# A change to a kernel

A Trainium2 kernel in Tile. Each change is traced through the code before it is run; then its result is given, and at the end why.

## The inputs

From the reference program:

~~~python
D_MODEL = 1024
BATCH = 1
SEQ = 1024
DEPTH = 1
GRID_W = 64
CTX_LEN = 256
N_MIXERS = 3
NORM_EPS = 1e-6
MOD_CHUNKS = 6
SHORT_CONV_WIDTH = 4
SHORT_CONV_PAD = (2, 1)
LRU_WIDTH = 1280
LRU_BLOCKS = 10
LRU_BLOCK = LRU_WIDTH // LRU_BLOCKS
RG_C = 8.0
HGRN_HEAD_DIM = 128
HGRN_HEADS = D_MODEL // HGRN_HEAD_DIM
HGRN_CHUNK = 32
SSD_INNER = 2 * D_MODEL
SSD_HEAD_DIM = 64
SSD_HEADS = SSD_INNER // SSD_HEAD_DIM
SSD_GROUPS = 8
SSD_HPG = SSD_HEADS // SSD_GROUPS
SSD_STATE = 128
SSD_BC = SSD_GROUPS * SSD_STATE
SSD_CONV_DIM = SSD_INNER + 2 * SSD_BC
SSD_CHUNK = 64
FFN_HIDDEN = 2816
FFN_CONV = 3
kernel_name = 'hybrid_rglru_hgrn2_ssd_convffn_dit'
~~~

The reference program's inputs, by name, type and shape:

~~~text
x: float32 [1, 1024, 1024]
c: float32 [1, 1024]
ctx: float32 [1, 256, 1024]
c_ctx: float32 [1024]
mod_w: float32 [1, 1024, 6144]
mod_b: float32 [1, 6144]
ffn_w_up: float32 [1, 1024, 5632]
ffn_conv_w: float32 [1, 3, 3, 5632]
ffn_conv_b: float32 [1, 5632]
ffn_w_down: float32 [1, 2816, 1024]
lru_w_in: float32 [1, 1024, 2560]
lru_conv_w: float32 [1, 4, 1280]
lru_conv_b: float32 [1, 1280]
lru_gate_w: float32 [1, 2, 2, 10, 128, 128]
lru_gate_b: float32 [1, 2, 2, 10, 128]
lru_lambda: float32 [1, 2, 1280]
lru_w_out: float32 [1, 1280, 1024]
hgrn_lb_logits: float32 [1, 2, 1024]
hgrn_w_in: float32 [0, 1024, 5120]
hgrn_norm_w: float32 [0, 128]
hgrn_w_out: float32 [0, 1024, 1024]
ssd_w_in: float32 [0, 1024, 6208]
ssd_conv_w: float32 [0, 4, 4096]
ssd_conv_b: float32 [0, 4096]
ssd_dt_bias: float32 [0, 2, 32]
ssd_a_log: float32 [0, 2, 32]
ssd_d: float32 [0, 32]
ssd_norm_w: float32 [0, 2048]
ssd_w_out: float32 [0, 2048, 1024]
final_norm_w: float32 [1024]
~~~

## The kernel

This version passes the check below.

~~~python
import itertools
from contextlib import ExitStack
import numpy as np
import concourse.bacc as bacc
import concourse.bass as bass
import concourse.tile as tile
from concourse import mybir
from concourse.masks import make_identity
from concourse._compat import with_exitstack
F32 = mybir.dt.float32
F32R = mybir.dt.float32r
AF = mybir.ActivationFunctionType
ALU = mybir.AluOpType
ENG = mybir.EngineType
PSUM = bass.MemoryType.PSUM
NOSYNC = mybir.DependencyInfo(mybir.DependencyClass.NoSync, mybir.DependencyReason.DATA)
P = 128
D = 1024
KD = D // P
CTX = 256
LAT = 1024
NTOK = CTX + LAT
LRU = 1280
NCH = LRU // P
FH = 2816
NF = FH // P
EPS = 1e-6
GW = 64
ROWS = LAT // GW
CHUNKS = ((0, 512), (512, 512), (1024, 256))
ON_PE = {(k, 0) for k in range(8)} | {(0, 1), (1, 1), (2, 1), (7, 1)}
PE_GAPS = {(3, 1): ((0, 0),), (4, 0): ((0, 1),), (4, 1): ((1, 0),)}
PE_NEXT = ((1, 1), (2, 0), (2, 1))
PE_STEPS = ((3, 0), (4, 0), (5, 0), (6, 0), (7, 0), (7, 1))
HF_DVE = {5, 6, 7}
REP = 16
XSPLIT = ((0, 512), (512, 1024), (1024, NTOK))
XLO_POOL = set()
HS_POOL = 0
MRAW = 5
GROUPS = tuple((j, j + 1) for j in range(0, NF, 2))
DOWN_LAST = {40: 3, 41: 1, 42: 2, 43: 3}
ON_ACT = {(9, 0), (9, 1)}
GL_POOL = set(range(2, 20))
C_CW = 0
C_CB = C_CW + 4 * NCH
C_GB = C_CB + NCH
C_LAM = C_GB + 4 * NCH
C_FW = C_LAM + 2 * NCH
C_FB = C_FW + 9 * 2 * NF
C_MB = C_FB + 2 * NF
C_C = C_MB + 6 * KD
NPAR = C_C + 2 * KD
@with_exitstack
def tile_kernel(ctx: ExitStack, tc: tile.TileContext, x, cx, par, mod_b, mod1, mod2, wyx, gw, w_out, w_up, w_down, fw, out):
    nc = tc.nc
    V, S, G, T = nc.vector, nc.scalar, nc.gpsimd, nc.tensor
    act = S.activation
    load = nc.sync.dma_start
    last = [None]
    def ordered(ins):
        if last[0] is not None:
            tc.add_manual_dep(ins.ins, last[0], NOSYNC, reason="table sets")
        last[0] = ins.ins.name
        return ins
    def pool(name, bufs=1, side=None, **kw):
        return tc.alloc_tile_pool(name=name, bufs=bufs, side=side, reuse_waits="tile", **kw)
    def lo_part(eng, lo, src, hi):
        eng.tensor_tensor(lo, src, hi.bitcast(F32), op=ALU.subtract)
    def mm(o, w, r, start, stop):
        T.matmul(o, w, r, start=start, stop=stop)
    const = ctx.enter_context(tc.tile_pool(name="const", bufs=1))
    ident = const.tile([P, P], F32, name="ident")
    make_identity(nc, ident)
    ones = const.tile([P, P], F32, name="ones")
    V.memset(ones, 1.0)
    ones_r = const.tile([P, P], F32R, name="ones_r")
    V.tensor_copy(ones_r, ones)
    pr = const.tile([P, NPAR], F32, name="pr")
    load(pr, par)
    silu_c = const.tile([P, KD, 2], F32, name="silu_c")
    V.tensor_scalar(pr[:, C_MB + KD:C_MB + 2 * KD], pr[:, C_MB + KD:C_MB + 2 * KD], 1.0, None, op0=ALU.add)
    md1 = const.tile([P, KD, 2, 2], F32, name="md1")
    eps = const.tile([P, 1], F32, name="eps")
    V.memset(eps, EPS)
    meps = const.tile([P, 1], F32, name="meps")
    V.memset(meps, -0.5 * EPS)
    stat = const.tile([P, 4, 26], F32, name="stat")
    def rstd_est(ss, nv, rs, src, junk):
        if src is not None:
            act(junk, src, AF.Square, accum_out=ss, scale=D ** -0.5)
        ordered(act(rs, ss, AF.Abs_reciprocal_sqrt, bias=eps))
        act(nv, ss, AF.Identity, bias=meps, scale=-0.5)
    def rstd_step(nv, rs, t):
        V.scalar_tensor_tensor(t, rs, rs, nv, op0=ALU.mult, op1=ALU.mult)
        V.scalar_tensor_tensor(rs, t, 1.5, rs, op0=ALU.add, op1=ALU.mult)
    dr = ctx.enter_context(tc.tile_pool(name="dr", bufs=1, space=bass.MemoryType.DRAM))
    gp = pool("gp", side="right")
    g1 = gp.tile([P, D], F32, name="g1")
    g2 = gp.tile([P, D], F32, name="g2")
    rp = pool("rp", side="right")
    sh2 = rp.tile([P, D], F32, name="sh2")
    sc2 = rp.tile([P, D], F32, name="sc2")
    hp = pool("h", side="right")
    hh, hl = {}, {}
    def h_tile(d, k, name):
        d[k] = hp.tile([P, NTOK], F32R, tag=f"{name}{k}", name=f"{name}{k}")
    def h_place(name):
        return hp.tile([P, NTOK], F32, tag=name, name="ld")[:, :D]
    wp = pool("w")
    ps_x = pool("ps_x", side="right", space=PSUM)
    ps_b = pool("ps_b", bufs=5, space=PSUM)
    def bank():
        return ps_b.tile([P, 512], F32, tag="pb", name="pb")
    def split(raw, lo_eng):
        wh = wp.tile([P, KD, P], F32R, tag="wh", name="wh", bufs=3)
        wl = wp.tile([P, KD, P], F32R, tag="wl", name="wl", bufs=3)
        S.copy(wh, raw)
        lo_part(lo_eng, wl, raw, wh)
        return wh, wl
    def load_weight(n):
        raw = wp.tile([P, KD, P], F32, tag="raw", name="raw", bufs=2)
        load(raw, wyx[n].rearrange("p (k m) -> p k m", k=KD))
        return raw
    def weight(n, lo_eng):
        return split(load_weight(n), lo_eng)
    def k_high(outs, spans, w, k):
        for i, ws in enumerate(w):
            for o, (a, n) in zip(outs, spans):
                mm(o, ws[:, k], hh[k][:, a:a + n], k == 0 and i == 0, False)
    def k_low(outs, spans, w, k):
        for o, (a, n) in zip(outs, spans):
            mm(o, w[0][:, k], hl[k][:, a:a + n], False, k == KD - 1)
    def k_step(outs, spans, w, k):
        wh, wl = w
        for o, (a, n) in zip(outs, spans):
            mm(o, wh[:, k], hh[k][:, a:a + n], k == 0, False)
            mm(o, wh[:, k], hl[k][:, a:a + n], False, False)
        for o, (a, n) in zip(outs, spans):
            mm(o, wl[:, k], hh[k][:, a:a + n], False, k == KD - 1)
    YS = ((CTX, 512), (CTX + 512, 512))
    def x_outs():
        xp = ps_x.tile([P, 1536], F32, tag="xp", name="xp")
        return xp, [xp[:, a:a + n] for a, n in CHUNKS]
    p0 = pool("p0")
    xT = p0.tile([P, KD, NTOK], F32, name="xT")
    def head_load(place, src):
        t = p0.tile([P, D], F32, tag="ld", name="ld", bufs=8) if place is None else h_place(place)
        load(t, src)
        return t
    def x_load(i):
        return head_load({8: "hh7", 9: "hh6"}.get(i), cx[i * P:(i + 1) * P] if i < 2 else x[(i - 2) * P:(i - 1) * P])
    def mod_load(k, s):
        mr[k, s] = head_load(None if s else f"hl{k}", mod1[k, :, s * D:(s + 1) * D])
    def mod_b1(k, s):
        return pr[:, C_MB + s * KD + k:C_MB + s * KD + k + 1]
    def mod_pe(k, s):
        i = 2 * k + s
        pm = pm_all[:, 2 * REP * i:2 * REP * (i + 1)]
        for kk in range(KD):
            mm(pm.rearrange("p (r v) -> p r v", v=2), mr[k, s][:, kk * P:(kk + 1) * P], silu_c[:, kk].unsqueeze(1).to_broadcast([P, REP, 2]), kk == 0, kk == KD - 1)
        pms[k, s] = pm
    def mod_dve(k, s):
        for v, row in enumerate((sh2, sc2)):
            V.scalar_tensor_tensor(junk, mr[k, s], 1.0, row, op0=ALU.mult, op1=ALU.mult, accum_out=md1[:, k, s, v:v + 1])
        V.tensor_scalar(md1[:, k, s], md1[:, k, s], mod_b1(k, s), None, op0=ALU.add)
    def modulate(k):
        for s in range(2):
            if (k, s) in ON_PE:
                act(md1[:, k, s], pms.pop((k, s))[:, :2], AF.Identity, bias=mod_b1(k, s))
        hf = xT[:, k]
        for v, t in ((1, slice(0, CTX)), (0, slice(CTX, NTOK))):
            shift, scale = (md1[:, k, s, v:v + 1] for s in range(2))
            if k in HF_DVE:
                V.tensor_scalar(hf[:, t], hf[:, t], scale, shift, op0=ALU.mult, op1=ALU.add)
            else:
                act(hf[:, t], hf[:, t], AF.Identity, bias=shift, scale=scale)
        if k:
            h_tile(hh, k, "hh")
        last[0] = S.copy(hh[k], hf).ins.name
    def low(k):
        h_tile(hl, k, "hl")
        lo_part(V, hl[k], xT[:, k], hh[k])
    def evac(p):
        for j, pts in zip((2 * p, 2 * p + 1), tps.pop(p)):
            for q, pt in enumerate(pts):
                o, pv = xT[:, 4 * q:4 * q + 4, j * P:(j + 1) * P], pt.rearrange("p (a b) -> p a b", a=4)
                (V.tensor_copy if j % 2 or q else S.copy)(o, pv)
                yield
    mr, pms, tps = {}, {}, {}
    with tc.manual_schedule(engines={ENG.PE, ENG.DVE, ENG.Activation}):
        act(silu_c, pr[:, C_C:].rearrange("p (t k) -> p k t", t=2), AF.Silu)
        act(stat[:, 0, :1], eps, AF.Abs_reciprocal_sqrt)
        xts = [x_load(j) for j in range(NTOK // P)]
        w_x = load_weight(NCH)
        mod_load(0, 0)
        h_tile(hh, 0, "hh")
        bp, _ = x_outs()
        bcs = [bp[:, :512], bp[:, 512:1024], bp[:, 1024:], bank()]
        for i, pb in enumerate(bcs):
            v, q = divmod(i, 2)
            for k in range(4):
                dg = xT[:, i, k * P:(k + 1) * P]
                V.tensor_scalar(dg, ident, silu_c[:, 4 * q + k, v:v + 1], None, op0=ALU.mult)
                mm(pb[:, k * P:(k + 1) * P], ones, dg, True, True)
        pm_all = bank()
        for p in range(5):
            ev = evac(p - 1) if p else iter(())
            ss, nv, rs, tm = (stat[:, j, 2 * p:2 * p + 2] for j in range(4))
            for j in range(2):
                act(hh[0][:, :D], xts[2 * p + j], AF.Square, accum_out=ss[:, j:j + 1], scale=D ** -0.5)
            ordered(act(rs, ss, AF.Abs_reciprocal_sqrt, bias=eps))
            next(ev, None)
            V.tensor_scalar(nv, ss, -0.5, -0.5 * EPS, op0=ALU.mult, op1=ALU.add)
            V.tensor_tensor(tm, rs, rs, op=ALU.mult)
            V.tensor_tensor(tm, tm, nv, op=ALU.mult)
            V.scalar_tensor_tensor(rs, tm, 1.5, rs, op0=ALU.add, op1=ALU.mult)
            tps[p] = []
            for a in range(2):
                j = 2 * p + a
                for block in PE_GAPS.get((p, a), ()):
                    mod_pe(*block)
                xt = xts[j]
                if a:
                    G.tensor_tensor(xt, xt, rs[:, a:a + 1].to_broadcast([P, D]), op=ALU.mult)
                else:
                    V.tensor_scalar(xt, xt, rs[:, a:a + 1], None, op0=ALU.mult)
                pts = [bank(), bank()]
                for k in range(KD):
                    T.transpose(pts[k // 4][:, k % 4 * P:(k % 4 + 1) * P], xt[:, k * P:(k + 1) * P], ident)
                tps[p].append(pts)
                if j < KD:
                    mod_load(j, 1)
                if j + 1 < KD:
                    mod_load(j + 1, 0)
                next(ev, None)
            for _ in ev:
                pass
            if p == 1:
                for i, pb in enumerate(bcs):
                    (S.copy if i < 2 else V.tensor_copy)((sh2, sc2)[i // 2][:, i % 2 * 512:i % 2 * 512 + 512], pb)
        w_y = load_weight(0)
        junk = h_place("hh7")
        w_x = split(w_x, V)
        for _ in evac(4):
            pass
        for block in PE_NEXT:
            mod_pe(*block)
        blocks = iter(PE_STEPS)
        sums = iter([(k, s) for k in range(KD) for s in range(2) if (k, s) not in ON_PE])
        def mod_next():
            block = next(sums, None)
            if block:
                mod_dve(*block)
        mod_next()
        modulate(0)
        low(0)
        xp, xo0 = x_outs()
        y0 = [bank(), bank()]
        ks = iter(range(KD))
        def y_step(n):
            for k in itertools.islice(ks, n):
                k_step(y0[:1], YS[:1], w_y, k)
        for k in range(KD):
            if k + 1 < KD:
                modulate(k + 1)
            mod_next()
            if k == 4:
                w_y = split(w_y, V)
            if k + 1 < KD:
                low(k + 1)
            k_high(xo0, CHUNKS, w_x, k)
            block = next(blocks, None)
            if block:
                mod_pe(*block)
            else:
                y_step(2)
            k_low(xo0, CHUNKS, w_x, k)
        y_step(KD)
        for k in range(KD):
            k_step(y0[1:], YS[1:], w_y, k)
    p0.release()
    gwp = pool("gwp")
    wk = pool("wk")
    mp = pool("mp")
    def mod_steps():
        for n, c in mods:
            acc = mp.tile([P, 512], F32, tag="macc", name="macc")
            G.memset(acc, 0.0)
            cols = n * D + c
            load(acc[0:1], mod_b[:, cols + 2 * D:cols + 2 * D + 512])
            yield
            for kk in range(KD):
                r = mp.tile([P, 512], F32, tag="mraw", name="mraw", bufs=MRAW)
                load(r, mod2[kk * P:(kk + 1) * P, cols:cols + 512])
                V.scalar_tensor_tensor(acc, r, silu_c[:, kk, 0:1], acc, op0=ALU.mult, op1=ALU.add)
                if kk == KD - 1:
                    full.append((n, c, acc))
                yield
    def mod_hi():
        if not full:
            return None
        n, c, acc = full.pop(0)
        ah = mp.tile([P, 512], F32R, tag="mraw", name="mah", bufs=MRAW)
        al = mp.tile([P, 512], F32R, tag="mraw", name="mal", bufs=MRAW)
        S.copy(ah, acc)
        return n, c, acc, ah, al
    def mod_lo(m):
        if m:
            n, c, acc, ah, al = m
            lo_part(V, al, acc, ah)
    def mod_sum(m):
        if not m:
            return None
        n, c, acc, ah, al = m
        pb = bank()
        mm(pb, ones_r, ah, True, False)
        mm(pb, ones_r, al, False, True)
        return n, c, pb
    def mod_done(m):
        if not m:
            return
        n, c, pb = m
        dst = (g1, sh2, sc2, g2)[n]
        V.tensor_scalar(dst[:, c:c + 512], pb, float(n == 2), None, op0=ALU.add)
    full = []
    mods = [(n, c) for n in range(4) for c in (0, 512)]
    rgd = dr.tile([NCH - 2, P, LAT], F32, name="rgd")
    rgd2 = [dr.tile([P, LAT], F32, name=f"rgd{t}") for t in (NCH - 2, NCH - 1)]
    def gate_weight(t):
        raw = wp.tile([P, 4, P], F32, tag="raw", name="raw", bufs=2)
        load(raw, gw[t].rearrange("p (k m) -> p k m", k=4))
        wh = gwp.tile([P, 4, P], F32R, tag="gh", name="gwh")
        wl = gwp.tile([P, 4, P], F32R, tag="gl", name="gwl")
        S.copy(wh, raw)
        lo_part(G, wl, raw, wh)
        return wh, wl
    def y_done(yb):
        gy = wk.tile([P, LAT], F32, tag="gy", name="gy", bufs=2)
        for q in range(2):
            ordered(act(gy[:, q * 512:(q + 1) * 512], yb[q], AF.Gelu_apprx_tanh))
        return gy
    def y_half(yb, q, w):
        for k in range(KD):
            k_step(yb[q:q + 1], YS[q:q + 1], w, k)
    def conv_centre(t, xp):
        xc = wk.tile([P, NTOK], F32, tag="xc", name="xc")
        act(xc, xp[:, :NTOK], AF.Identity, bias=pr[:, C_CB + t:C_CB + t + 1], scale=pr[:, C_CW + t * 4 + 2:C_CW + t * 4 + 3])
        return xc
    def conv_taps(t, xp, xc):
        for tap in (0, 1, 3):
            s = tap - 2
            for a, b in ((0, CTX), (CTX, NTOK)):
                oa, ob = max(a, a - s), min(b, b - s)
                V.scalar_tensor_tensor(xc[:, oa:ob], xp[:, oa + s:ob + s], pr[:, C_CW + t * 4 + tap:C_CW + t * 4 + tap + 1], xc[:, oa:ob], op0=ALU.mult, op1=ALU.add)
    def conv_split(xc):
        xh = wk.tile([P, NTOK], F32R, tag="xh", name="xh")
        xl = wk.tile([P, NTOK], F32R, tag="xl", name="xl")
        for i, (a, b) in enumerate(XSPLIT):
            S.copy(xh[:, a:b], xc[:, a:b])
            lo_part(G if i in XLO_POOL else V, xl[:, a:b], xc[:, a:b], xh[:, a:b])
        return xc, xh, xl
    def gate_mm(xs, w, d, g):
        _, xh, xl = xs
        wh, wl = w
        j = 2 * d + g
        bs = [bank() for _ in CHUNKS]
        for b, (a, n) in zip(bs, CHUNKS):
            mm(b[:, :n], wh[:, j], xh[:, a:a + n], True, False)
            mm(b[:, :n], wh[:, j], xl[:, a:a + n], False, False)
            mm(b[:, :n], wl[:, j], xh[:, a:a + n], False, True)
        return bs
    def gate_sig(t, d, g, bs):
        j = 2 * d + g
        gb = pr[:, C_GB + j * NCH + t:C_GB + j * NCH + t + 1]
        dst = wk.tile([P, NTOK], F32, tag="rb"[g], name="rb"[g], bufs=(3, 2)[g])
        for b, (a, n) in zip(bs, CHUNKS):
            o = dst[:, a:a + n] if g == 0 else b[:, :n]
            ordered(act(o, b[:, :n], AF.Sigmoid, bias=gb))
        return dst
    def gate_mul(dst, bs, xc):
        for b, (a, n) in zip(bs, CHUNKS):
            V.tensor_tensor(dst[:, a:a + n], b[:, :n], xc[:, a:a + n], op=ALU.mult)
    def decay_a(t, d, r, a):
        c = d * NCH + t
        ordered(act(a, r, AF.Exp, scale=sp[:, 4, c:c + 1]))
    def decay_b(t, d, r):
        c = d * NCH + t
        ordered(act(r, r, AF.Tanh, scale=sp[:, 5, c:c + 1]))
    def decay(t, d, r):
        a = wk.tile([P, NTOK], F32, tag="a", name="a", bufs=2)
        decay_a(t, d, r, a)
        decay_b(t, d, r)
        return a
    def recur(d, a, r, b):
        recur_in(a, r, b)
        recur_scan(d, a, b)
    def recur_in(a, r, b):
        V.scalar_tensor_tensor(r, a, 1.0, r, op0=ALU.add, op1=ALU.mult)
        V.tensor_tensor(b, b, r, op=ALU.mult)
    def recur_scan(d, a, b):
        if d == 0:
            V.tensor_tensor_scan(a, a, b, 0.0, op0=ALU.mult, op1=ALU.add)
        else:
            V.tensor_tensor_scan(a[:, CTX - 1::-1], a[:, CTX - 1::-1], b[:, CTX - 1::-1], 0.0, op0=ALU.mult, op1=ALU.add)
            V.tensor_tensor_scan(a[:, NTOK - 1:CTX - 1:-1], a[:, NTOK - 1:CTX - 1:-1], b[:, NTOK - 1:CTX - 1:-1], a[:, 0:1], op0=ALU.mult, op1=ALU.add)
    def both(a_t, r):
        hs = r[:, :LAT]
        V.tensor_tensor(hs, a_t[0][:, CTX:], a_t[1][:, CTX:], op=ALU.add)
        return hs
    def gated(t, hs, gy):
        (G if t < HS_POOL else V).tensor_tensor(hs, hs, gy, op=ALU.mult)
        load(rgd[t] if t < NCH - 2 else rgd2[t - NCH + 2], hs)
    wpairs, wraw = {}, {}
    op = None
    def wo_load(c, m):
        wraw[c, m] = wp.tile([P, 2, 512], F32, tag="raw", name="wor", bufs=2)
        load(wraw[c, m], w_out[2 * m * P:(2 * m + 2) * P, c * 512:(c + 1) * 512].rearrange("(k p) n -> p k n", p=P))
    def wo_split(pl, c, m, lo):
        raw = wraw.pop((c, m))
        wh = pl.tile([P, 2, 512], F32R, tag="wh", name="woh", bufs={id(wp): 3, id(op): 2}[id(pl)])
        wl = pl.tile([P, 2, 512], F32R, tag="wl", name="wol", bufs={id(wp): 3, id(op): 2}[id(pl)])
        S.copy(wh, raw)
        lo_part(lo, wl, raw, wh)
        wpairs[c, m] = wh, wl
    def wo_pair(pl, c, m, lo=G):
        wo_load(c, m)
        wo_split(pl, c, m, lo)
    def rg_load(pl, i, bufs):
        m = NCH if pl is op else NCH - 2
        gh, gl = (pl.tile([P, m, P], F32R, tag=n, name=n, bufs=bufs)[:, :NCH - 2] for n in ("rgh", "rgl"))
        raw = (opa if i == 0 else op if i % 2 else op0).tile([P, NCH - 2, P], F32, tag="rgr", name="rgr")
        load(raw, rgd[:, :, i * P:(i + 1) * P].rearrange("t p n -> p t n"))
        return gh, gl, raw
    def rg_all(i):
        gh = op.tile([P, NCH, P], F32R, tag="rgh", name="rgh", bufs=2)
        gl = op.tile([P, NCH, P], F32R, tag="rgl", name="rgl", bufs=2)
        raw = op.tile([P, NCH - 2, P], F32, tag="rgr", name="rgr")
        r2 = op.tile([P, 2, P], F32, tag="rg2", name="rg2", bufs=2)
        cols = slice(i * P, (i + 1) * P)
        load(raw, rgd[:, :, cols].rearrange("t p n -> p t n"))
        for j in range(2):
            load(r2[:, j], rgd2[j][:, cols])
        rgs[i] = gh, gl, raw, r2
    def rg_split(i):
        gh, gl, raw, r2 = rgs[i]
        S.copy(gh[:, :NCH - 2], raw)
        S.copy(gh[:, NCH - 2:], r2)
        lo_part(V, gl[:, :NCH - 2], raw, gh[:, :NCH - 2])
        lo_part(V, gl[:, NCH - 2:], r2, gh[:, NCH - 2:])
    def out_mm(pb, c, i, ks):
        for k in ks:
            wh, wl = wpairs[c, k // 2]
            if c == 0 and k >= NCH - 2:
                gh, gl = (r[:, i * P:(i + 1) * P] for r in last2[k])
            else:
                gh, gl = (r[:, k] for r in rgs[i][:2])
            mm(pb, gh, wh[:, k % 2], k == 0, False)
            mm(pb, gl, wh[:, k % 2], False, False)
            mm(pb, gh, wl[:, k % 2], False, k == NCH - 1)
    NL = 2 * NCH
    lam = pr[:, C_LAM:C_LAM + NL]
    sp = const.tile([P, 6, NL], F32, name="sp")
    def exp_lambda():
        ordered(act(sp[:, 0], lam, AF.Abs))
        ordered(act(sp[:, 0], sp[:, 0], AF.Exp, scale=-1.0))
    def softplus_lambda():
        V.tensor_scalar(sp[:, 1], sp[:, 0], 2.0, None, op0=ALU.add)
        V.reciprocal(sp[:, 1], sp[:, 1])
        V.tensor_tensor(sp[:, 1], sp[:, 1], sp[:, 0], op=ALU.mult)
        V.tensor_tensor(sp[:, 2], sp[:, 1], sp[:, 1], op=ALU.mult)
        V.memset(sp[:, 3], 1.0 / 19.0)
        for n in (17, 15, 13, 11, 9, 7, 5, 3, 1):
            V.tensor_tensor(sp[:, 3], sp[:, 3], sp[:, 2], op=ALU.mult)
            V.tensor_scalar(sp[:, 3], sp[:, 3], 1.0 / n, None, op0=ALU.add)
        V.scalar_tensor_tensor(sp[:, 3], sp[:, 3], 2.0, sp[:, 1], op0=ALU.mult, op1=ALU.mult)
        V.tensor_scalar(sp[:, 0], lam, -1.0, 0.0, op0=ALU.mult, op1=ALU.max)
        V.tensor_tensor(sp[:, 3], sp[:, 3], sp[:, 0], op=ALU.add)
        V.tensor_scalar(sp[:, 4], sp[:, 3], -8.0, None, op0=ALU.mult)
        V.tensor_scalar(sp[:, 5], sp[:, 3], 4.0, None, op0=ALU.mult)
    with tc.manual_schedule(engines={ENG.PE, ENG.DVE, ENG.Activation, ENG.Pool}):
        exp_lambda()
        xc = conv_centre(0, xp)
        wg = gate_weight(0)
        wx = weight(NCH + 1, G)
        conv_taps(0, xp, xc)
        gy = wk.tile([P, LAT], F32, tag="gy", name="gy", bufs=2)
        ordered(act(gy[:, :512], y0[0], AF.Gelu_apprx_tanh))
        xs = conv_split(xc)
        softplus_lambda()
        ordered(act(gy[:, 512:], y0[1], AF.Gelu_apprx_tanh))
        wy = weight(1, G)
        prev = None
        steps = mod_steps()
        def gate(d, g):
            bs = gate_mm(xs, wg, d, g)
            (r_t, b_t)[g][d] = dst = gate_sig(t, d, g, bs)
            return dst, bs
        def mod(n):
            for _ in range(n):
                next(steps, None)
        for t in range(NCH - 1):
            r_t, b_t = {}, {}
            xp, xo = x_outs()
            ks = iter(range(KD))
            def x_steps(n):
                for _ in range(n):
                    k_step(xo, CHUNKS, wx, next(ks))
            gate(0, 0)
            x_steps(1)
            if prev:
                recur_in(prev[1][0], prev[2][0], prev[3][0])
                recur_scan(0, prev[1][0], prev[3][0])
                mod(1)
            i0 = gate(0, 1)
            mh = mod_hi()
            if prev:
                recur_in(prev[1][1], prev[2][1], prev[3][1])
            gate_mul(*i0, xs[0])
            x_steps(2)
            gate(1, 0)
            if prev:
                recur_scan(1, prev[1][1], prev[3][1])
            mod_lo(mh)
            if prev:
                hs = both(prev[1], prev[2][1])
                gated(prev[0], hs, prev[4])
            x_steps(1)
            i1 = gate(1, 1)
            pm = mod_sum(mh)
            mod(3)
            wg = gate_weight(t + 1)
            wx_next = weight(NCH + t + 2, G) if t < NCH - 2 else wo_pair(wp, 0, 0)
            gate_mul(*i1, xs[0])
            mod_done(pm)
            if t == NCH - 2:
                assert not full and next(steps, 0) == 0
                mp.release()
                opa = pool("opa")
                rg0 = rg_load(opa, 0, 1)
            x_steps(4)
            a_t = {d: wk.tile([P, NTOK], F32, tag="a", name="a", bufs=2) for d in range(2)}
            decay_a(t, 0, r_t[0], a_t[0])
            decay_b(t, 0, r_t[0])
            decay_a(t, 1, r_t[1], a_t[1])
            mod(4)
            xc = conv_centre(t + 1, xp)
            decay_b(t, 1, r_t[1])
            if t == NCH - 2:
                S.copy(rg0[0], rg0[2])
                lo_part(G, rg0[1], rg0[2], rg0[0])
            wy_next = weight(t + 2, G) if t < NCH - 2 else wo_pair(wp, 0, 1)
            conv_taps(t + 1, xp, xc)
            yb = [bank(), bank()]
            for q in range(2):
                y_half(yb, q, wy)
            wx, wy = wx_next, wy_next
            ordered(act(r_t[0], r_t[0], AF.Sqrt))
            mod(1)
            xs = conv_split(xc)
            ordered(act(r_t[1], r_t[1], AF.Sqrt))
            prev = t, a_t, r_t, b_t, gy
            gy = y_done(yb)
        t = NCH - 1
        r_t, b_t = {}, {}
        gate(0, 0)
        recur(0, prev[1][0], prev[2][0], prev[3][0])
        i0 = gate(0, 1)
        gate_mul(*i0, xs[0])
        gate(1, 0)
        recur_in(prev[1][1], prev[2][1], prev[3][1])
        i1 = gate(1, 1)
        hp.release()
        ps_x.release()
        ps_f = pool("ps_f", bufs=3, side="right", space=PSUM)
        op = pool("op", side="right")
        op0 = pool("op0", side="right")
        wo_load(0, 2)
        wo_load(0, 3)
        rgs = {0: rg0, 1: rg_load(op0, 1, 3), 2: rg_load(op0, 2, 3)}
        wo_split(wp, 0, 2, V)
        wo_split(op, 0, 3, V)
        wo_load(0, 4)
        S.copy(rgs[1][0], rgs[1][2])
        S.copy(rgs[2][0], rgs[2][2])
        lo_part(V, rgs[1][1], rgs[1][2], rgs[1][0])
        rgs[3] = rg_load(op0, 3, 3)
        recur_scan(1, prev[1][1], prev[3][1])
        lo_part(V, rgs[2][1], rgs[2][2], rgs[2][0])
        rgs[4] = rg_load(op, 4, 2)
        wo_load(1, 0)
        a_t = [wk.tile([P, NTOK], F32, tag=tag, name="a") for tag in ("xh", "xl")]
        for d in range(2):
            decay_a(t, d, r_t[d], a_t[d])
            decay_b(t, d, r_t[d])
        hs8 = both(prev[1], prev[2][1])
        gated(prev[0], hs8, prev[4])
        pbs = {}
        def first(i):
            pbs[i] = ps_f.tile([P, 512], F32, tag="pb", name="pb") if i in (2, 3, 4) else bank()
            out_mm(pbs[i], 0, i, range(NCH - 2))
        first(0)
        first(1)
        for d in range(2):
            ordered(act(r_t[d], r_t[d], AF.Sqrt))
        gate_mul(*i1, xs[0])
        first(2)
        V.tensor_copy(rgs[3][0], rgs[3][2])
        lo_part(V, rgs[3][1], rgs[3][2], rgs[3][0])
        rgs[5] = rg_load(op, 5, 2)
        last2 = {NCH - 2: [op0.tile([P, LAT], F32R, name=f"r8{n}") for n in "hl"]}
        recur_in(a_t[0], r_t[0], b_t[0])
        recur_scan(0, a_t[0], b_t[0])
        first(3)
        S.copy(rgs[4][0], rgs[4][2])
        S.copy(last2[NCH - 2][0], hs8)
        lo_part(V, rgs[4][1], rgs[4][2], rgs[4][0])
        rgs[6] = rg_load(op0, 6, 3)
        first(4)
        S.copy(rgs[5][0], rgs[5][2])
        lo_part(V, rgs[5][1], rgs[5][2], rgs[5][0])
        rgs[7] = rg_load(op0, 7, 3)
        recur_in(a_t[1], r_t[1], b_t[1])
        lo_part(V, last2[NCH - 2][1], hs8, last2[NCH - 2][0])
        wo_split(op, 0, 4, V)
        wo_load(1, 1)
        first(5)
        recur_scan(1, a_t[1], b_t[1])
        for i in range(6):
            out_mm(pbs[i], 0, i, (NCH - 2,))
        for i in (6, 7):
            S.copy(rgs[i][0], rgs[i][2])
        hs = both(a_t, r_t[1])
        gated(t, hs, gy)
        last2[NCH - 1] = [op0.tile([P, LAT], F32R, tag=n, name=f"r9{n}", bufs=3) for n in ("rgh", "rgl")]
        for q in range(2):
            cols = slice(q * 512, (q + 1) * 512)
            S.copy(last2[NCH - 1][0][:, cols], hs[:, cols])
            lo_part(V, last2[NCH - 1][1][:, cols], hs[:, cols], last2[NCH - 1][0][:, cols])
        for i in range(6):
            out_mm(pbs[i], 0, i, (NCH - 1,))
        for i in (6, 7):
            lo_part(V, rgs[i][1], rgs[i][2], rgs[i][0])
        opa.release()
        wk.release()
        gwp.release()
        x1p = pool("x1")
        x1 = [x1p.tile([P, D], F32, name=f"x1_{i}") for i in range(KD)]
        def x1_load(i):
            load(x1[i], x[i * P:(i + 1) * P])
        def to_gated(i):
            V.tensor_tensor(pbs[i], pbs[i], g1[:, cs], op=ALU.mult)
        def to_x1(i):
            V.tensor_tensor(x1[i][:, cs], pbs[i], x1[i][:, cs], op=ALU.add)
        cs = slice(0, 512)
        for i in range(4):
            x1_load(i)
        rg_all(0)
        for i in range(4, KD):
            x1_load(i)
        for i in range(3):
            to_gated(i)
        to_x1(0)
        to_gated(3)
        to_x1(1)
        for i in (6, 7):
            pbs[i] = bank()
        for m in range(5):
            for i in (6, 7):
                out_mm(pbs[i], 0, i, (2 * m, 2 * m + 1))
            wo_split(wp if m < 3 else op, 1, m, V)
            if m < 3:
                wo_load(1, m + 2)
            if m == 0:
                to_gated(4)
                to_x1(2)
                to_gated(5)
                to_x1(3)
            elif m == 1:
                rg_split(0)
                rg_all(1)
                to_x1(4)
                to_x1(5)
            elif m == 3:
                rg_split(1)
        for i in (6, 7):
            to_gated(i)
            to_x1(i)
        op0.release()
        op1 = pool("op1", side="right")
        tiles = [n for j in range(NF) for n in (j, NF + j)]
        wu = {}
        us = {}
        def up_load(n):
            raw = wp.tile([P, KD, P], F32, tag="raw", name="raw", bufs=2)
            load(raw, w_up[n].rearrange("p (k m) -> p k m", k=KD))
            return raw
        def weight_up(n):
            return split(up_load(n), G)
        def up_psum(pos):
            return (ps_u2 if pos % 3 == 2 else ps_u).tile([P, LAT], F32, tag="u", name="u")
        def up_k(pos, u, q, k):
            wh, wl = wu[tiles[pos]]
            o, s = u[:, q * 512:(q + 1) * 512], slice(q * 512, (q + 1) * 512)
            mm(o, wh[:, k], h2h[:, k, s], k == 0, False)
            mm(o, wh[:, k], h2l[:, k, s], False, False)
            mm(o, wl[:, k], h2h[:, k, s], False, k == KD - 1)
        raw = up_load(tiles[0])
        wu[tiles[0]] = [op1.tile([P, KD, P], F32R, tag=n, name=n) for n in ("wh", "wl")]
        S.copy(wu[tiles[0]][0], raw)
        lo_part(V, wu[tiles[0]][1], raw, wu[tiles[0]][0])
        raw = up_load(tiles[1])
        ps_f.release()
        ps_b.release()
        ps_d = pool("ps_d", bufs=2, space=PSUM)
        ps_u = pool("ps_u", bufs=2, space=PSUM)
        ps_t = pool("ps_t", bufs=2, side="right", space=PSUM)
        h2p = pool("h2")
        h2h = h2p.tile([P, KD, LAT], F32R, name="h2h")
        h2l = h2p.tile([P, KD, LAT], F32R, name="h2l")
        xns, pts = {}, {}
        def turn(i):
            pts[i] = [ps_t.tile([P, 512], F32, tag="pt", name="pt") for q in range(2)]
            for k in range(KD):
                T.transpose(pts[i][k // 4][:, k % 4 * P:(k % 4 + 1) * P], xns[i][:, k * P:(k + 1) * P], ident)
        def h2_part(i, hi):
            for q, pt in enumerate(pts[i]):
                pv = pt.rearrange("p (k n) -> p k n", k=4)
                oh, ol = (t[:, 4 * q:4 * q + 4, i * P:(i + 1) * P] for t in (h2h, h2l))
                if hi:
                    S.copy(oh, pv)
                else:
                    lo_part(V, ol, pv, oh)
        cs = slice(512, D)
        for i in range(KD):
            if i + 2 < KD:
                rg_all(i + 2)
            pbs[i] = ps_d.tile([P, 512], F32, tag="pd", name="pd")
            out_mm(pbs[i], 1, i, range(2))
            if i > 1:
                turn(i - 2)
                h2_part(i - 2, True)
            out_mm(pbs[i], 1, i, range(2, NCH))
            if i > 1:
                h2_part(i - 2, False)
            to_gated(i)
            to_x1(i)
            if i + 2 < KD:
                rg_split(i + 2)
            if i == KD - 1:
                wu[tiles[1]] = split(raw, V)
            xns[i] = op1.tile([P, D], F32, tag="xn", name="xn", bufs=2)
            ss, nv, rs, tm = (stat[:, j, 10 + i:11 + i] for j in range(4))
            rstd_est(ss, nv, rs, x1[i], xns[i])
            rstd_step(nv, rs, tm)
            V.scalar_tensor_tensor(xns[i], x1[i], rs, sc2, op0=ALU.mult, op1=ALU.mult)
            V.tensor_tensor(xns[i], xns[i], sh2, op=ALU.add)
        for p in range(2):
            us[p] = up_psum(p)
        for k in range(3):
            up_k(0, us[0], 0, k)
        turn(KD - 2)
        h2_part(KD - 2, True)
        h2_part(KD - 2, False)
        for k in range(3, KD):
            up_k(0, us[0], 0, k)
        for k in range(KD // 2):
            up_k(1, us[1], 0, k)
        turn(KD - 1)
        h2_part(KD - 1, True)
        h2_part(KD - 1, False)
        for k in range(KD // 2, KD):
            up_k(1, us[1], 0, k)
        for p in range(2):
            for k in range(KD):
                up_k(p, us[p], 1, k)
    op1.release()
    op.release()
    rp.release()
    ps_t.release()
    ps_u2 = pool("ps_u2", side="right", space=PSUM)
    fp = pool("fp", side="right")
    TAPS = [(dy, dx) for dy in (-1, 0, 1) for dx in (-1, 0, 1) if (dy, dx) != (0, 0)]
    def conv2d(pos):
        n = tiles[pos]
        u = us.pop(pos)
        acc = fp.tile([P, LAT], F32, tag="acc", name="acc", bufs=3)
        def w(dy, dx):
            c = C_FW + (3 * (dy + 1) + dx + 1) * 2 * NF + n
            return pr[:, c:c + 1]
        act(acc, u, AF.Identity, bias=pr[:, C_FB + n:C_FB + n + 1], scale=w(0, 0))
        uv = u.rearrange("p (a b) -> p a b", b=GW)
        av = acc.rearrange("p (a b) -> p a b", b=GW)
        for dy, dx in TAPS:
            r0, r1 = max(0, -dy), ROWS - max(0, dy)
            c0, c1 = max(0, -dx), GW - max(0, dx)
            o = av[:, r0:r1, c0:c1]
            V.scalar_tensor_tensor(o, uv[:, r0 + dy:r1 + dy, c0 + dx:c1 + dx], w(dy, dx), o, op0=ALU.mult, op1=ALU.add)
        return acc
    gs, ws = {}, {}
    def down_weight(j, c):
        pl, n, tags = (fp, 512, ("dr", "dh", "dl")) if c is not None else (wp, D, ("raw", "wh", "wl"))
        cs = slice(c * 512, (c + 1) * 512) if c is not None else slice(0, D)
        raw, wh, wl = (pl.tile([P, n], dt, tag=tag, name=tag, bufs=nb)
                       for tag, dt, nb in zip(tags, (F32, F32R, F32R), (2, 4, 4) if c is not None else (2, 3, 3)))
        load(raw, w_down[j * P:(j + 1) * P, cs])
        G.tensor_tensor(raw, raw, g2[:, cs], op=ALU.mult)
        S.copy(wh, raw)
        lo_part(G, wl, raw, wh)
        for q in range(2) if c is None else (c,):
            o = q * 512 if c is None else 0
            ws[j, q] = wh[:, o:o + 512], wl[:, o:o + 512]
    def down(group, i, c, idle_act=False, bank=ps_d):
        pd = bank.tile([P, 512], F32, tag="pd", name="pd")
        ts = slice(i * P, (i + 1) * P)
        for m, j in enumerate(group):
            (wh, wl), (gh, gl) = ws[j, c], gs[j]
            mm(pd, gh[:, ts], wh, m == 0, False)
            mm(pd, gl[:, ts], wh, False, False)
            mm(pd, gh[:, ts], wl, False, m == len(group) - 1)
        xs = x1[i][:, c * 512:(c + 1) * 512]
        if idle_act:
            t = fp.tile([P, 512], F32, tag="dr", name="dt", bufs=2)
            S.copy(t, pd)
            G.tensor_tensor(xs, t, xs, op=ALU.add)
        else:
            V.tensor_tensor(xs, pd, xs, op=ALU.add)
    def prepare(g, c):
        return lambda: [down_weight(j, c) for j in GROUPS[g]]
    NG = len(GROUPS)
    todo = [(0, prepare(0, 0)), (0, prepare(0, 1))]
    for g in range(NG - 1):
        for c in range(2):
            todo += [(1, lambda g=g, i=i, c=c: down(GROUPS[g], i, c, (g, c) in ON_ACT)) for i in range(KD)]
            if g + 1 < NG - 1:
                todo.append((0, prepare(g + 1, c)))
    todo.reverse()
    def down_step(n):
        while n and todo:
            is_product, f = todo.pop()
            f()
            n -= is_product
    for pos in range(len(tiles)):
        n_down = 0 if pos < 5 else DOWN_LAST.get(pos, 4)
        if pos == 4:
            down_step(0)
        if pos > 1:
            us[pos] = up_psum(pos)
            for q in range(2):
                for k in range(KD):
                    up_k(pos, us[pos], q, k)
                    if k % 4 == 3 and n_down:
                        down_step(1)
                        n_down -= 1
        wu.pop(tiles[pos])
        if pos + 2 < len(tiles):
            wu[tiles[pos + 2]] = weight_up(tiles[pos + 2])
        else:
            down_weight(GROUPS[-1][pos + 2 - len(tiles)], None)
        acc = conv2d(pos)
        if pos % 2 == 0:
            aa = acc
        else:
            ordered(act(aa, aa, AF.Silu))
            V.tensor_tensor(aa, aa, acc, op=ALU.mult)
            gh = fp.tile([P, LAT], F32R, tag="gh", name="gh", bufs=4)
            gl = fp.tile([P, LAT], F32R, tag="gl", name="gl", bufs=4)
            S.copy(gh, aa)
            lo_part(G if pos // 2 in GL_POOL else V, gl, aa, gh)
            gs[pos // 2] = gh, gl
    down_step(len(todo))
    fwb = g1
    load(fwb, fw.to_broadcast([P, D]))
    for pl in (ps_u2, ps_u, ps_d):
        pl.release()
    ps_d = pool("ps_e", bufs=8, space=PSUM)
    ordered(act(stat[:, 2, 25:26], eps, AF.Abs_reciprocal_sqrt))
    def rows_sum(i):
        o = fp.tile([P, D], F32, tag="acc", name="o", bufs=3)
        ss, nv, rs = (stat[:, j, 18 + i:19 + i] for j in range(3))
        for c in range(2):
            cs = slice(c * 512, (c + 1) * 512)
            down(GROUPS[-1], i, c, bank=ps_d)
            if i == KD - 1:
                act(o[:, cs], x1[i][:, cs], AF.Square, accum_out=(rs, ss)[c], scale=D ** -0.5)
        if i:
            rows_out(i - 1, os.pop(i - 1))
        if i == KD - 1:
            V.tensor_tensor(ss, ss, rs, op=ALU.add)
            V.tensor_tensor(o[:, :512], x1[i][:, :512], fwb[:, :512], op=ALU.mult)
        rstd_est(ss, nv, rs, x1[i] if i < KD - 1 else None, o)
        os[i] = o
    def rows_out(i, o):
        nv, rs, t = (stat[:, j, 18 + i:19 + i] for j in range(1, 4))
        rstd_step(nv, rs, t)
        rows = out[i * P:(i + 1) * P]
        if i < KD - 1:
            V.scalar_tensor_tensor(o, x1[i], rs, fwb, op0=ALU.mult, op1=ALU.mult)
            load(rows, o)
        else:
            S.mul(o[:, :512], o[:, :512], rs)
            S.dma_start(rows[:, :512], o[:, :512])
            V.scalar_tensor_tensor(o[:, 512:], x1[i][:, 512:], rs, fwb[:, 512:], op0=ALU.mult, op1=ALU.mult)
            load(rows[:, 512:], o[:, 512:])
    with tc.manual_schedule(engines={ENG.PE, ENG.DVE, ENG.Activation}):
        os = {}
        for i in range(KD):
            rows_sum(i)
        rows_out(KD - 1, os.pop(KD - 1))
    ps_d.release()
    for pl in (fp, gp, h2p, x1p, wp):
        pl.release()
def kernel(*, x, c, ctx, c_ctx, mod_w, mod_b, ffn_w_up, ffn_conv_w, ffn_conv_b, ffn_w_down, lru_w_in, lru_conv_w,
           lru_conv_b, lru_gate_w, lru_gate_b, lru_lambda, lru_w_out, final_norm_w, **unused):
    def cols(a):
        return np.asarray(a).reshape(-1, P).T
    def tiles(w):
        n = w.shape[1] // P
        return np.ascontiguousarray(w.reshape(KD, P, n, P).transpose(2, 1, 0, 3).reshape(n, P, KD * P))
    from concourse.bass_utils import run_bass_kernel_spmd
    arr = np.asarray
    mod_w = arr(mod_w)[0]
    par = np.concatenate([
        cols(arr(lru_conv_w)[0].reshape(4, NCH, P).transpose(1, 0, 2)),
        cols(lru_conv_b), cols(lru_gate_b), cols(lru_lambda), cols(ffn_conv_w), cols(ffn_conv_b), cols(mod_b),
        cols(c), cols(c_ctx)], axis=1)
    assert par.shape == (P, NPAR)
    mod1 = np.empty((KD, P, 2, D), np.float32)
    for k in range(KD):
        for s in range(2):
            w = mod_w[:, s * D + k * P:s * D + (k + 1) * P]
            mod1[k, :, s] = w.reshape(KD, P, P).transpose(1, 0, 2).reshape(P, D) if (k, s) in ON_PE else w.T
    gate = arr(lru_gate_w)[0].reshape(4, NCH, P, P).transpose(1, 2, 0, 3).reshape(NCH, P, 4 * P)
    ins = {
        "x": arr(x)[0], "cx": arr(ctx)[0], "par": par, "mod_b": arr(mod_b),
        "mod1": mod1.reshape(KD, P, 2 * D), "mod2": mod_w[:, 2 * D:],
        "wyx": tiles(arr(lru_w_in)[0]), "gw": gate, "w_out": arr(lru_w_out)[0], "w_up": tiles(arr(ffn_w_up)[0]),
        "w_down": arr(ffn_w_down)[0], "fw": arr(final_norm_w).reshape(1, D),
    }
    ins = {k: np.ascontiguousarray(v) for k, v in ins.items()}
    nc = bacc.Bacc("TRN2", target_bir_lowering=False, num_devices=1)
    aps = {k: nc.dram_tensor(f"{k}_dram", v.shape, mybir.dt.from_np(v.dtype), kind="ExternalInput").ap() for k, v in ins.items()}
    out = nc.dram_tensor("out_0_dram", (LAT, D), F32, kind="ExternalOutput").ap()
    with tile.TileContext(nc) as tc:
        tile_kernel(tc, *[aps[k] for k in ins], out)
    nc.finalize()
    r = run_bass_kernel_spmd(nc, [{f"{k}_dram": v for k, v in ins.items()}], core_ids=[0])
    return r.results[0]["out_0_dram"].reshape(1, LAT, D)
~~~

## The check

Each version is built for the chip and then run in the instruction-level simulator with its race detector on. The run must end, and the outputs must be finite and agree with the reference within bounds. A version can fail by a data race, a semaphore race, a deadlock, NaN or inf, wrong values, a read of memory that it has not written, or a refusal by the build. The simulator fills memory that was never written with NaN and refuses most reads of bytes that still belong to an earlier tile. Tile gives a tile its slot at its first write; tiles of one tag take their slots in the order in which the code first writes them, while other ready work may be reordered; a deadlock over slots is found when the kernel is built.

## Change 1, to the kernel above

~~~diff
--- before.py
+++ after.py
@@ -28,12 +28,12 @@
 GW = 64
 ROWS = LAT // GW
 CHUNKS = ((0, 512), (512, 512), (1024, 256))
-ON_PE = {(k, 0) for k in range(8)} | {(0, 1), (1, 1), (2, 1), (7, 1)}
+ON_PE = {(k, 0) for k in range(8)} | {(0, 1), (1, 1), (2, 1)}
 PE_GAPS = {(3, 1): ((0, 0),), (4, 0): ((0, 1),), (4, 1): ((1, 0),)}
-PE_NEXT = ((1, 1), (2, 0), (2, 1))
-PE_STEPS = ((3, 0), (4, 0), (5, 0), (6, 0), (7, 0), (7, 1))
+PE_NEXT = ((1, 1), (2, 0))
+PE_STEPS = ((2, 1), (3, 0), (4, 0), (5, 0), (6, 0), (7, 0))
 HF_DVE = {5, 6, 7}
-REP = 16
+REP = 32
 XSPLIT = ((0, 512), (512, 1024), (1024, NTOK))
 XLO_POOL = set()
 HS_POOL = 0
@@ -155,19 +155,20 @@
     def mod_b1(k, s):
         return pr[:, C_MB + s * KD + k:C_MB + s * KD + k + 1]
     def mod_pe(k, s):
-        i = 2 * k + s
-        pm = pm_all[:, 2 * REP * i:2 * REP * (i + 1)]
+        if k not in pms:
+            pms[k] = bank().rearrange("p (s r v) -> p s r v", s=8, v=2)
         for kk in range(KD):
-            mm(pm.rearrange("p (r v) -> p r v", v=2), mr[k, s][:, kk * P:(kk + 1) * P], silu_c[:, kk].unsqueeze(1).to_broadcast([P, REP, 2]), kk == 0, kk == KD - 1)
-        pms[k, s] = pm
+            mm(pms[k][:, s], mr[k, s][:, kk * P:(kk + 1) * P], silu_c[:, kk].unsqueeze(1).to_broadcast([P, REP, 2]), kk == 0, kk == KD - 1)
+    def mod_take(k):
+        pm = pms.pop(k)
+        for s in range(2):
+            if (k, s) in ON_PE:
+                act(md1[:, k, s], pm[:, s, 0], AF.Identity, bias=mod_b1(k, s))
     def mod_dve(k, s):
         for v, row in enumerate((sh2, sc2)):
             V.scalar_tensor_tensor(junk, mr[k, s], 1.0, row, op0=ALU.mult, op1=ALU.mult, accum_out=md1[:, k, s, v:v + 1])
         V.tensor_scalar(md1[:, k, s], md1[:, k, s], mod_b1(k, s), None, op0=ALU.add)
     def modulate(k):
-        for s in range(2):
-            if (k, s) in ON_PE:
-                act(md1[:, k, s], pms.pop((k, s))[:, :2], AF.Identity, bias=mod_b1(k, s))
         hf = xT[:, k]
         for v, t in ((1, slice(0, CTX)), (0, slice(CTX, NTOK))):
             shift, scale = (md1[:, k, s, v:v + 1] for s in range(2))
@@ -203,7 +204,6 @@
                 dg = xT[:, i, k * P:(k + 1) * P]
                 V.tensor_scalar(dg, ident, silu_c[:, 4 * q + k, v:v + 1], None, op0=ALU.mult)
                 mm(pb[:, k * P:(k + 1) * P], ones, dg, True, True)
-        pm_all = bank()
         for p in range(5):
             ev = evac(p - 1) if p else iter(())
             ss, nv, rs, tm = (stat[:, j, 2 * p:2 * p + 2] for j in range(4))
@@ -220,6 +220,8 @@
                 j = 2 * p + a
                 for block in PE_GAPS.get((p, a), ()):
                     mod_pe(*block)
+                    if block == (0, 1):
+                        mod_take(0)
                 xt = xts[j]
                 if a:
                     G.tensor_tensor(xt, xt, rs[:, a:a + 1].to_broadcast([P, D]), op=ALU.mult)
@@ -237,15 +239,19 @@
             for _ in ev:
                 pass
             if p == 1:
-                for i, pb in enumerate(bcs):
-                    (S.copy if i < 2 else V.tensor_copy)((sh2, sc2)[i // 2][:, i % 2 * 512:i % 2 * 512 + 512], pb)
+                for i in (3, 2):
+                    V.tensor_copy((sh2, sc2)[i // 2][:, i % 2 * 512:i % 2 * 512 + 512], bcs[i])
         w_y = load_weight(0)
         junk = h_place("hh7")
+        for i in (0, 1):
+            S.copy(sh2[:, i * 512:i * 512 + 512], bcs[i])
         w_x = split(w_x, V)
         for _ in evac(4):
             pass
         for block in PE_NEXT:
             mod_pe(*block)
+            if block == (1, 1):
+                mod_take(1)
         blocks = iter(PE_STEPS)
         sums = iter([(k, s) for k in range(KD) for s in range(2) if (k, s) not in ON_PE])
         def mod_next():
@@ -254,7 +260,6 @@
                 mod_dve(*block)
         mod_next()
         modulate(0)
-        low(0)
         xp, xo0 = x_outs()
         y0 = [bank(), bank()]
         ks = iter(range(KD))
@@ -264,15 +269,15 @@
         for k in range(KD):
             if k + 1 < KD:
                 modulate(k + 1)
+            low(k)
+            if k == 3:
+                w_y = split(w_y, V)
             mod_next()
-            if k == 4:
-                w_y = split(w_y, V)
-            if k + 1 < KD:
-                low(k + 1)
             k_high(xo0, CHUNKS, w_x, k)
             block = next(blocks, None)
             if block:
                 mod_pe(*block)
+                mod_take(block[0])
             else:
                 y_step(2)
             k_low(xo0, CHUNKS, w_x, k)
@@ -712,7 +717,7 @@
         raw = up_load(tiles[1])
         ps_f.release()
         ps_b.release()
-        ps_d = pool("ps_d", bufs=2, space=PSUM)
+        ps_d = pool("ps_d", bufs=2, side="right", space=PSUM)
         ps_u = pool("ps_u", bufs=2, space=PSUM)
         ps_t = pool("ps_t", bufs=2, side="right", space=PSUM)
         h2p = pool("h2")
~~~

### Trace

1. The diff in order.
 - `ON_PE` loses (7,1); `PE_NEXT` and `PE_STEPS` shift (2,1) into the k loop; `REP` goes from 16 to 32.
 - `mod_pe` takes one `bank()` (tag "pb", 5 slots) per k instead of the shared `pm_all`; the new `mod_take(k)` does the ACT reads into `md1`.
 - `modulate` loses those reads; `mod_take` is called after blocks (0,1), (1,1) and each `PE_STEPS` block.
 - `bcs[3]`, `bcs[2]` are copied on VectorE at p == 1; `bcs[0]`, `bcs[1]` on ScalarE after the p loop.
 - `low(0)` and `low(k)` move behind `modulate(k+1)`; the `w_y` split moves from k == 4 to k == 3.
 - `ps_d` moves to the right side of PSUM.

2. Shapes. `rearrange("p (s r v) -> p s r v", s=8, v=2)` on 512 columns gives r = 32, which equals `REP`. `pms[k][:, s]` is [P, 32, 2], 64 contiguous fp32 columns inside one bank, matching the moving operand `to_broadcast([P, REP, 2])`. `pm[:, s, 0]` is [P, 2], as is `md1[:, k, s]`. Source PSUM and destination SBUF are legal for ScalarE.

3. Does the second start in a bank harm the first block? `mod_pe(0,1)` starts with `kk == 0` in the bank holding the finished (0,0). The Trainium skill's PSUM page says a first matmul clears the written-bits of the bank, not the data. Block (0,0) has already issued all eight of its matmuls and is not accumulated again, so its columns 0..63 stay; (0,1) fills 64..127. The same holds for k = 1 and k = 2.

4. Is any unwritten column read? For k = 3..7 only s = 0 is written, and `mod_take` reads s only `if (k, s) in ON_PE`. With (7,1) removed, k = 7 reads only s = 0. No NaN source there.

5. Who fills `md1[:, 7, 1]` now? `sums` is (3,1), (4,1), (5,1), (6,1), (7,1). `mod_next` runs once before `modulate(0)` and then once per k: (3,1), then k=0 (4,1), k=1 (5,1), k=2 (6,1), k=3 (7,1). `modulate(7)` comes at k = 6. The host stores `w.T` for blocks outside `ON_PE`, which is the layout `mod_dve` multiplies with `sh2`/`sc2`. Values agree.

6. Are the PE shifts in time? `modulate(0)` needs take(0), issued at p=4, a=0; `modulate(1)` at k=0 needs take(1), issued in the `PE_NEXT` loop. `modulate(2)` at k=1 needs take(2), issued at k=0 after block (2,1). `modulate(3)` at k=2 needs take(3) from k=1. The last, `modulate(7)` at k=6, needs take(7) from k=5. Each writer precedes its reader in code, so Tile records the dependence.

7. Is there a cycle in the loop? On ScalarE, take(k+2) of trip k waits for PE's `mod_pe`, which stands behind `k_high(k)` and `k_low(k-1)`. Those need `hh[k]` (ScalarE, trip k-1) and `hl[k-1]` (VectorE, trip k-1). Middle trip k=4: `modulate(5)` on VectorE needs take(5) of k=3, behind `k_high(3)` and `k_low(2)`, thus `low(2)`, two trips back. `low(4)` follows `modulate(5)` on VectorE, and nothing on PE before `k_low(4)` needs it. All edges point backwards in code order.

8. Slots of "pb", five of them. `bcs[3]` plus j=0 and j=1 transposes make 1 + 4 = 5. At p=1 the transposes take slots freed by `evac(0)`, whose copies need only earlier PE work; `bcs[3]` is freed at the end of p=1. At p=3: j=6 (2), `pms[0]` (1), j=7 (2) = 5, once `evac(2)` has drained j=4 and j=5. Does that drain wait on j=7? Its copies read only p=2 transposes, so no.

9. At p=4 all five are live when `mod_pe(0,1)` writes its existing bank; no new slot is needed. Before take(0), ScalarE has run the first `evac(3)` copy, which frees one slot of j=6. j=8 needs two: that slot, and then `pms[0]` by take(0) or j=6's second by VectorE. take(0) waits only on `mod_pe(0,1)`, which precedes j=8 on PE. `pms[1]` and j=9 take what remains from j=6, j=7 and `pms[0]`; live at the end: j=8 (2), `pms[1]`, j=9 (2) = 5.

10. After the loop, `evac(4)` reads finished transposes and stands before take(1) on ScalarE, so `pms[2]` gets a slot. From there at most a couple of `pms` banks are live, and all are taken by k=5. `y0[0]` is first written at k=6 by `y_step(2)`, `y0[1]` later: two banks. The next block's gate takes three more, 5 in all.

11. Moved `bcs` copies. `sh2` is written by `S.copy` before `mod_next()` first reads it. The `bp` tile keeps its three banks longer, and `xp` is first written by `k_high(xo0, ...)` at k=0. Could ScalarE wait on `xp`? The `S.copy` needs the early `ones` matmuls and nothing of `xp`, so PE simply waits for it. Indices (3,2) both select `sc2`, halves 512..1023 and 0..511, as formerly.

12. Slot sharing in "h". `mr[2,1]` lies in `hl2` and is now read at k=0; `low(2)` overwrites it at k=2. `mr[7,1]` in `hl7` is read by VectorE at k=3, `low(7)` writes at k=7. `junk` in `hh7` is last written by `mod_dve(7,1)` at k=3; `hh[7]` is first written in `modulate(7)` at k=6. `mr[k,0]` tiles reuse the eight "ld" slots of `xts[0..7]`, none of which waits on a `mr` reader.

13. `low(k)` runs for k = 0..7 before `k_low(k)` in each trip, reading `xT[:, k]` and `hh[k]` made by `modulate(k)`. The `w_y` split at k=3 precedes `y_step` at k=6; tag "wh" holds two of three buffers.

14. `ps_d` on the right. After `ps_f.release()` and `ps_b.release()` PSUM is empty: `ps_d` 2 + `ps_t` 2 on the right, `ps_u` 2 × 2 banks on the left, 8 in all. Is the release order a stack? `ps_t` sits over `ps_d` and goes first; `ps_u2` (2 banks) takes its place; the end releases `ps_u2, ps_u, ps_d`, so top first on each side. `ps_d` falls on banks of the former `ps_f`, whose tiles 2, 3, 4 are last read by `to_x1` on VectorE well before the first `out_mm(pbs[i], 1, ...)`.

15. Does a tile survive `bank().rearrange(...)`? `h_place` also returns a view of an unnamed tile, `hp.tile(...)[:, :D]`, and accesses are tracked through the view.

16. Weighing: no fault stands. The riskiest new access is the per-k bank `pms[1]`, claimed with all five slots busy at p=4; `mod_take(0)` on block (0,1), together with `evac(3)`, closes it. The forecast is a pass.

Verdict before the run: it passes the check (chance of passing: 88 in 100).

### Result

The version passed the check.

## Why change 1 passed

A near version read memory that it had not written, or went out of bounds:

~~~text
RuntimeError: Attempt to read data for sbuf tensor md1_71 (id: 11) accessed memory that's uninitialized
~~~

From that version to this one:

~~~diff
--- before.py
+++ after.py
@@ -29,8 +29,8 @@
 ROWS = LAT // GW
 CHUNKS = ((0, 512), (512, 512), (1024, 256))
-ON_PE = {(k, 0) for k in range(8)} | {(0, 1), (1, 1), (2, 1), (7, 1)}
+ON_PE = {(k, 0) for k in range(8)} | {(0, 1), (1, 1), (2, 1)}
 PE_GAPS = {(3, 1): ((0, 0),), (4, 0): ((0, 1),), (4, 1): ((1, 0),)}
 PE_NEXT = ((1, 1), (2, 0))
-PE_STEPS = ((2, 1), (3, 0), (4, 0), (5, 0), (6, 0), (7, 0), (7, 1))
+PE_STEPS = ((2, 1), (3, 0), (4, 0), (5, 0), (6, 0), (7, 0))
 HF_DVE = {5, 6, 7}
 REP = 32
@@ -278,8 +278,7 @@
             if block:
                 mod_pe(*block)
-                if block[0] < 7 or block[1]:
-                    mod_take(block[0])
-            if k > 4:
-                y_step(1 + (k == 7))
+                mod_take(block[0])
+            else:
+                y_step(2)
             k_low(xo0, CHUNKS, w_x, k)
         y_step(KD)
~~~

The easiest place to break is the moment `md1` is filled. Before the change `modulate` copied the PSUM sums itself, just ahead of reading them. Now `mod_take` does it elsewhere, so each `mod_take(k)` must come in the code before `modulate(k)`. Trip k calls `modulate(k + 1)` first, so `modulate(7)` comes at k = 6. Six `PE_STEPS` entries end with (7, 0) at k = 5, where `mod_take(block[0])` fills `md1[:, 7, 0]`. Block (7, 1), now outside `ON_PE`, is summed by `mod_dve` in trip k = 3.

The near version kept (7, 1) in `ON_PE` and had seven steps, with (7, 1) at k = 6. Its condition `block[0] < 7 or block[1]` skipped the take at (7, 0), so the only take for k = 7 came in trip 6, after `modulate(7)` had read `md1[:, 7]`. No write preceded that read, and Tile orders only what the code writes first. The message names `md1_71` as uninitialized but not the columns; they are those of k = 7, since in the near version every other column of `md1` is written in the code before its `modulate` reads it. The deciding rule is the code's own order, with the check's rule that unwritten memory may as a rule not be read.

The trace in hindsight. Steps 5 and 6 decided it: writers of `md1[:, 7]` at k = 3 and k = 5, reader at k = 6. Step 9 is loose, not wrong in its result, where it says "take(0) waits only on `mod_pe(0,1)`": `mod_take(0)` loops over both s and also reads block (0,0), but PE runs that block earlier, at p = 3, a = 1, so the wait on (0,1) covers it. Step 12 is false about the places: `head_load(None if s else f"hl{k}", ...)` puts `mr[k, 0]` in `hl{k}` and `mr[k, 1]` in the "ld" slots of `xts[0..7]`, the reverse of what it says. Its conclusion stands: `mr[7, 0]` in `hl7` is read by `mod_pe(7, 0)` at k = 5, before `low(7)` at k = 7, and no later tile takes the "ld" slots of `mr[2, 1]` and `mr[7, 1]` before `p0` is released. Step 15 calls the `h_place` tile "unnamed", but it is built with `name="ld"`; its claim that accesses are tracked through the view was an inference. Step 14's placing of `ps_d` on banks of `ps_f` is likewise inferred from the side argument. The pass settles the slot doubts of steps 8 to 10 for the build and the simulator; a chip run is not run.

To carry over. When a copy is moved out of the function that consumes it into a software-pipelined loop, list for the first and last index the trip that writes and the trip that reads, including the lookahead call at the top of the trip.
